# A change to a kernel

A Trainium2 kernel in raw Bass. Each change is traced through the code before it is run; then its result is given, and at the end why.

## The inputs

From the reference program:

~~~python
D_MODEL = 1024
BATCH = 1
SEQ = 256
DEPTH = 2
GRID_W = 64
N_HEADS = 16
HEAD_DIM = D_MODEL // N_HEADS
MAX_WIN_ROWS = 8
WIN_COLS = 16
COL_QBLOCK = 16
COL_BAND = COL_QBLOCK + WIN_COLS
NEG_INF = -1e30
CONV_WIDTH = 3
PEER_HEADS = 8
PEER_N_KEYS = 128
PEER_N_EXPERTS = PEER_N_KEYS * PEER_N_KEYS
PEER_TOPK = 16
PEER_KEY_DIM = 256
PEER_HALF_DIM = PEER_KEY_DIM // 2
PEER_TOK_CHUNK = 128
N_MIXERS = 2
RMS_EPS = 1e-6
HEAD_DIM_2 = 64
ROPE_THETA = 10000.0
NORM_EPS = 1e-6
Q_BLOCK = 128
NEG_INF_2 = -1e30
FORCE_SELECT = 1e9
NSA_HEADS = 8
NSA_KV_GROUPS = 2
NSA_HEADS_PER_GROUP = NSA_HEADS // NSA_KV_GROUPS
NSA_CMP_LEN = 32
NSA_CMP_STRIDE = 16
NSA_SEL_LEN = 64
NSA_SEL_TOPK = 16
NSA_WINDOW = 512
NSA_BRANCHES = 3
MOBA_HEADS = 8
MOBA_BLOCK = 256
MOBA_TOPK = 3
MEM_LEN = 256
MEM_HEADS = 4
RET_HEADS = 4
RET_QK_DIM = D_MODEL // RET_HEADS
RET_V_DIM = 2 * D_MODEL // RET_HEADS
RET_CHUNK = 128
NSA_Q_W = NSA_HEADS * HEAD_DIM_2
NSA_KV_W = NSA_KV_GROUPS * HEAD_DIM_2
def setup_inputs(seed=0):
    out = dict(first_inputs(seed))
    for name, value in second_inputs(seed + 1).items():
        if name != "x":
            out[name + "_2"] = value
    return out
def setup_inputs(seed=0):
    import zlib
    import numpy as np
    out = dict(_drawn_inputs(seed))
    spreads = {}
    factors = {'norm_ffn': 4.047,
     'l0_norm_g_2': 8.0,
     'l0_nsa_gate_b_2': 8.0,
     'l0_cmp_pe_k_2': 8.0,
     'l0_cmp_pe_v_2': 3.538,
     'l1_norm_g_2': 2.773,
     'l1_w_mem_kv_2': 3.07,
     'mem_norm_g_2': 8.0,
     'final_norm_g_2': 2.791}
    for name, (base, spread) in spreads.items():
        noise = np.random.default_rng([zlib.crc32(name.encode()), seed]).standard_normal(out[name].shape)
        drawn = base * np.exp(spread * noise) if base else spread * noise
        out[name] = jnp.asarray(drawn.astype(out[name].dtype))
    for name, factor in factors.items():
        out[name] = (out[name] * factor).astype(out[name].dtype)
    return out
~~~

## The kernel

This version passes the check below. Parts that the changes do not touch are left out, as marked.

~~~python
import math
from contextlib import ExitStack
import numpy as np
import concourse.bass as bass
from concourse import mybir
F32 = mybir.dt.float32
F32R = mybir.dt.float32r
BF16 = mybir.dt.bfloat16
U32 = mybir.dt.uint32
I32 = mybir.dt.int32
ALU = mybir.AluOpType
ACT = mybir.ActivationFunctionType
AX = mybir.AxisListType.X
P = 128
SEQ, D = 256, 1024
TT = SEQ // P
KT = D // P
# ... lines 18 to 23 left out
PEER_HEADS, N_KEYS, TOPK = 8, 128, 16
HP = 2 * PEER_HEADS
# ... lines 26 to 50 left out
WO_TURN, CONV_TURN, EVEN_TURN, ROWS_AFTER, ROWS_EARLY, ROWS_CONV = 30, 6, 2, 7, 2, 3
ARENA = 32768
L_QT, L_KT, L_V, L_BIAS, L_OT, L_PT = 0, 2048, 4096, 6144, 16384, 20480
P_LOW = 16384
P_QT, P_SC, P_KEYS, P_TOP = P_LOW, P_LOW + 4096, P_LOW + 8192, P_LOW + 10240
# ... lines 56 to 66 left out
UNIT = 1024
UKT = 2
RAW, SPLIT = 4, 2
# ... lines 70 to 101 left out
        self.at = {}
        self.bank, self.turn, self.own = [], [], []
        self.filled, self.told = [0] * 8, [0] * 8
        self.next = {ring: 0 for ring in self.RINGS}
    def add(self, name, count=1, own=True, ring="all"):
        for _ in range(count):
            b = self.RINGS[ring][self.next[ring] % len(self.RINGS[ring])]
            self.next[ring] += 1
            self.at.setdefault(name, []).append(len(self.bank))
            self.bank.append(b)
            self.turn.append(self.filled[b])
            self.filled[b] += 1
            self.told[b] += own
            self.own.append(self.told[b] if own else None)
    def of(self, name, k=0):
        return self.at[name][k]
# ... lines 118 to 146 left out
def even_pairs(n, lag=0):
    return [p for p, at in enumerate(EV_AT) if at + lag == n]
ODD_PLAN = {
    (0, 0): [("turn", 2)],
# ... lines 151 to 158 left out
    (10, 0): [("silu", 0), ("z", 0)], (10, 2): [("zT", 1), ("zT", 2)], (10, 3): [("z_low", 1), ("z_low", 2)],
    (11, 0): [("silu", 1), ("z", 1)], (11, 2): [("zT", 3), ("zT", 4)], (11, 3): [("z_low", 3), ("z_low", 4)],
    (12, 0): [("silu", 2), ("z", 2)], (12, 2): [("zT", 5), ("zT", 6)], (12, 3): [("z_low", 5), ("z_low", 6), ("silu", 3)],
    (13, 0): [("z", 3), ("ahead", 3), ("z_low", 7), ("z_low", 8)],
}
ODD_YT = (8, 0, 1, 2, 3, 4, 5, 6, 7)
ODD_LATE = {2: (7, 8)}
# ... lines 166 to 171 stand in the diff
NA_SCALED = 1
NA_JOINED = (20, 22, 24, 27)
NA = [(kind, a) for n in range(QKV_UNITS + 8) for kind, at in (("S", NA_S), ("T", NA_T))
      for a in range(NA_HEADS) if at[a] == n]
def na_steps(n):
    return [k for k, (kind, a) in enumerate(NA) if {"S": NA_S, "T": NA_T}[kind][a] == n]
# ... lines 178 to 181 left out
for _p, _n in enumerate(EV_AT):
    EVEN_PLAN.setdefault((_n // 4, _n % 4), []).insert(0, ("ev", _p))
for _s, _steps in enumerate(OM_STEPS):
    ODD_PLAN.setdefault((5 + (_s + 1) // 4, (_s + 1) % 4), []).extend(_steps)
def build(nc, d, out):
    ctx = ExitStack()
    with ctx:
# ... lines 189 to 196 left out
        def place(name, shape, dt=F32, at=None):
            size = math.prod(shape[1:]) * (2 if dt == BF16 else 4)
            if at is None:
                at = place_at[0]
                place_at[0] += (size + 63) // 64 * 64
            place_of[name] = at
            return nc.alloc_sbuf_tensor_at(name, list(shape), dt, offset=at)
        place_of = {}
        resid = place("resid", [P, TT, D])
        x_both = place("x_both", [P, 2, KT, SEQ], F32R)
        xh, xl = x_both[:, 0], x_both[:, 1]
        raw = place("raw", [P, RAW, UNIT])
        wh, wl = place("wh", [P, SPLIT, UNIT], F32R), place("wl", [P, SPLIT, UNIT], F32R)
        arena = place("arena", [P, ARENA])
        aux = place("aux", [P, 7456])
        ident = place("ident", [P, P])
        gains = place("gains", [P, len(NORMS), KT])
        small = place("small", [P, 64])
        convw = place("convw", [P, KT, 3])
        pos_i = place("pos_i", [P, TT], I32)
        gate_b = place("gate_b", [P, 24])
        pe_k = place("pe_k", [P, CMP_LEN])
        pe_v = place("pe_v", [P, CMP_LEN])
        w2k = place("w2k", [P, 2, HEAD])
        w2v = place("w2v", [P, HEAD])
        ret_stats = place("ret_stats", [P, RET_HEADS * TT, 2])
        bn = place("bn", [P, TT, 6])
        assert place_at[0] <= nc.sbuf_usable_end, (place_at[0], nc.sbuf_usable_end)
        def parts(name, words, tiles):
            size = tiles * SEQ
# ... lines 227 to 232 stand in the diff
        ev_out = parts("ev_out", E_YT, EVEN_OUT // P)
        od_out = [place(f"od_out_{p}", [P, ODD_OUT // P, SEQ], F32R, place_of["arena"] + 4 * words)
                  for p, words in zip("hl", (O_YT, O_YT_LOW))]
        x_in = [xh, xl]
        tail_w = [place(f"tail_w{p}", [P, SPLIT, UNIT], F32R, place_of["arena"] + 4 * (L_TAIL + k * SPLIT * UNIT))
                  for k, p in enumerate("hl")]
        tail_g = [place(f"tail_g{p}", [P, SPLIT, SEQ], F32R, place_of["arena"] + 4 * (L_TAIL + 2 * SPLIT * UNIT + k * SPLIT * SEQ))
                  for k, p in enumerate("hl")]
        warm = place("warm", [P, 512], BF16, place_of["arena"] + 4 * L_PT)
        at = place_of["aux"]
        lanes = place("lanes", [P, N_KEYS], BF16, at)
        at += 2 * N_KEYS
        weight_high = place("weight_high", [P, SEQ], F32, at)
        at += 4 * SEQ
        key_pairs = place("key_pairs", [P, SEQ, 2, 2], BF16, at)
        at += 2 * 4 * SEQ
        rest_pairs = place("rest_pairs", [P, 2, SEQ, 2], BF16, at)
        at += 2 * 4 * SEQ
        onehot = place("onehot", [P, RING, QUAD, 2, N_KEYS], BF16, at)
        at += 2 * RING * QUAD * 2 * N_KEYS
        first = place("first", [P, FIRSTS, 3, QUAD, N_KEYS], BF16, at)
        at += 2 * FIRSTS * 3 * QUAD * N_KEYS
        late = place("late", [P, 2, SEQ], F32, at)
# ... lines 256 to 260 left out
        def view(off, *shape):
            n = math.prod(shape)
            names = "abcd"[:len(shape)]
            v = arena[:, off:off + n]
            if len(shape) == 1:
                return v
            return v.rearrange(f"p ({' '.join(names)}) -> p {' '.join(names)}",
                               **{c: s for c, s in zip(names[1:], shape[1:])})
# ... lines 269 to 276 left out
        J = Jobs()
        units = []
        first_unit, chunk_end = {}, {}
        def weight(name, w, cols, order=None, chunks=None, rows=None):
            first_unit[name], chunk_end[name] = len(units), []
            for c0, n in chunks or [(c * CHUNK, min(CHUNK, cols - c * CHUNK)) for c in order or range(-(-cols // CHUNK))]:
                for k0 in (g * UKT * P for g in rows or range(w.shape[0] // (UKT * P))):
                    units.append((w[k0:k0 + UKT * P, c0:c0 + n].rearrange("(k p) n -> p k n", p=P), UKT, n))
                chunk_end[name].append(len(units))
        def weight_in(name, w, order):
            first_unit[name] = len(units)
            for c, u in order:
                units.append((w[u * UKT * P:(u + 1) * UKT * P, c * CHUNK:(c + 1) * CHUNK].rearrange("(k p) n -> p k n", p=P),
# ... lines 290 to 295 stand in the diff
            first_unit[f"down{layer}"] = len(units)
# ... lines 297 to 307 stand in the diff
        weight("even_in", d["l0_w_in_2"], EVEN_W, chunks=EVEN_COLS)
        weight("even_out", d["l0_w_out_2"], D, rows=EVEN_YT)
        weight("odd_in", d["l1_w_in_2"], ODD_W, ODD_CHUNKS)
        weight("odd_out", d["l1_w_out_2"], D, rows=ODD_YT)
        SEC = [("nsa_s", NSA_HEADS), ("nsa_w", NSA_HEADS), ("moba", MOBA_HEADS), ("mem_e", MEM_HEADS)]
        J.add("norm_attn", 2, ring="other")
        for n in range(QKV_UNITS + 8):
            if n < QKV_UNITS and n % 4 == 0:
                J.add("qkv", 2, own=False, ring="projection")
                J.add("norm_attn", 2 * (n == 0), ring="other")
            elif n == QKV_UNITS:
                J.add("wo", 4, own=False, ring="projection")
            J.add("na", len(na_steps(n)), ring="other")
            J.add("na_oT", NA_JOINED.count(n), ring="other")
# ... lines 322 to 332 stand in the diff
        J.add("norm_conv", 2, ring="projection"); J.add("conv_in", 2, own=False, ring="projection")
        J.add("norm_conv", 2, ring="projection"); J.add("rows_conv", ring="other")
        J.next["projection"] += 2
        J.add("conv_in", 10, own=False, ring="projection")
        J.add("conv_out", 4, own=False, ring="other"); J.add("norm_peer1", 2, ring="projection")
        J.next["projection"] += 2
        query_jobs(1, "other")
        J.add("norm_mem", 4, ring="projection"); J.add("mem0", 2, own=False, ring="projection")
        J.add("norm_even", 4, ring="other"); J.add("mem1", 2, own=False, ring="projection")
        def add_jobs(name, chunks, plan):
            for c in range(chunks + 1):
                if c < chunks:
                    J.add(name, 2, own=False, ring="projection")
                for u in range(KT // UKT):
                    if name == "even_in":
                        J.add("evO", len(even_pairs(4 * c + u, EV_O)), ring="other")
                        J.add("evT", 2 * len(even_pairs(4 * c + u, EV_T)), ring="other")
                    for kind, k in plan.get((c, u), ()):
                        if kind == "ev":
                            J.add("evS", 2, ring="other")
                        elif kind in ("omS", "omT", "omO"):
                            J.add(kind, 1 + (kind != "omO"), ring="other")
# ... lines 355 to 373 left out
        unit_of = {}
# ... lines 375 to 377 left out
        def bank(j):
            return banks[J.bank[j]]
# ... lines 380 to 392 left out
        read = [sem(f"bank{b}_read") for b in range(8)]
        def wait_filled(eng, j):
            if j in unit_of:
                eng.wait_ge(units_used, unit_of[j])
            else:
                eng.wait_ge(filled[J.bank[j]], J.own[j])
        def wait_read(eng, j):
            eng.wait_ge(read[J.bank[j]], J.turn[j] + 1)
# ... lines 401 to 413 left out
        hi_ready, lo_ready = sem("unit_high_ready"), sem("unit_low_ready")
        units_used = sem("units_used")
        x_whole, x_high, x_low = sem("x_whole"), sem("x_high"), sem("x_low")
# ... lines 417 to 458 left out
        def split_groups():
            order, n = {}, 0
# ... lines 461 to 466 left out
        XG = split_groups()
# ... lines 468 to 495 left out
        rows, rows_squared = aux_view(6144, SEQ), aux_view(6400, SEQ)
        x_tmp = aux_view(0, 4, 4 * P)
# ... lines 498 to 587 left out
        def _(sp):
# ... lines 589 to 592 left out
            def load(n):
                src, kts, cols = units[n]
                if n >= RAW:
                    sp.wait_ge(lo_ready, n - RAW + 1)
# ... lines 597 to 599 left out
            for kk, done in enumerate((first_landed, landed[0])):
                sp.dma_start(raw[:, 0, kk * CHUNK:(kk + 1) * CHUNK], units[0][0][:, kk, :]).then_inc(done, 16)
            load_x(1)
            n = 1
            while n < len(units):
# ... lines 605 to 609 left out
                for name in ("w_upT", "w_down"):
                    with sp.Fori(0, N_KEYS // RAW) as i:
                        for k in range(RAW):
                            sp.wait_ge(lo_ready, unit_wait(n + k - RAW + 1, i))
# ... lines 614 to 624 left out
        def _(pool):
# ... lines 626 to 659 left out
            for g in range(4):
                pool.wait_ge(units_used, 1 + 5 * g)
                pool.dma_start(na_bias[:, 4 * g:4 * g + 4], d["na_bias"][:, 4 * g:4 * g + 4])\
                    .then_inc(extra_loaded[f"bias{g}"], 16)
            def dump(name):
                if DEBUG:
                    pool.wait_ge(residual_ready, 4 * RES[name])
                    pool.dma_start(d["dbg"][RES[name] - 1], resid[:]).then_inc(sem("dbg"), 16)
            for layer, done in enumerate(("wo", "conv")):
# ... lines 669 to 674 stand in the diff
                    pool.wait_ge(up_copied, unit_wait(joined(layer, t) + 1, i))
                    pool.tensor_tensor(acts[:, bass.ds(i * 4 + t, 1), :].rearrange("p a b -> p (a b)"), halves[:, 0], halves[:, 1], ALU.add)\
                        .then_inc(up_summed, 1)
                for c0, c1 in SPANS:
                    if together(c0):
                        with pool.Fori(0, (c1 - c0) // 4) as i:
                            for t in range(c0, c0 + 4):
# ... lines 682 to 685 left out
                if layer == 1:
# ... lines 687 to 691 left out
                    pool.wait_ge(units_used, first_unit["down1"] + HALF)
# ... lines 693 to 726 left out
        def _(pe):
            at = [0]
            def take(name, k):
                j = J.of(name, k)
                assert j == at[0], (name, k, j, at[0])
                at[0] += 1
                if J.turn[j]:
                    pe.wait_ge(read[J.bank[j]], J.turn[j])
                return j
            def done(ins, j):
                ins.then_inc(filled[J.bank[j]], 1)
            unit = [0]
            def split_ready(name, n):
                pe.wait_ge(x_low, XG[name] + n)
            def norm(name, src=resid):
                for g in range(4):
                    j = take(f"norm_{name}", g)
                    t, k0 = g % 2, (g // 2) * 4
                    if g < 2:
                        pe.wait_ge(scale_ready, 2 * SCALES.index(name) + t + 1)
# ... lines 747 to 750 left out
            def turn(name, after, groups):
                for g in groups:
                    j = take(f"norm_{name}", g)
                    t, k0 = g % 2, (g // 2) * 4
                    if after:
                        pe.wait_ge(residual_ready, 4 * (RES[after] - 1) + g + 1)
                    elif g == 0:
                        pe.wait_ge(ident_loaded, 16)
                    if not after:
                        pe.wait_ge(x_loaded[g], 16)
                    for k in range(4):
                        last = pe.transpose(bank(j)[:, k * P:(k + 1) * P], resid[:, t, (k0 + k) * P:(k0 + k + 1) * P], ident[:])
                    done(last, j)
            def turn_rows(job, name):
                j = take(job, 0)
                pe.wait_ge(row_scale, ROW_SCALES.index(name) + 1)
                for t in range(TT):
                    last = pe.transpose(bank(j)[:, t * P:(t + 1) * P], token[:, t:t + 1].to_broadcast([P, P]), ident[:])
                done(last, j)
            def norm_parts(name):
                return lambda k0: split_ready(f"norm_{name}", 2 if k0 < 4 else 4)
            def project(name, forms, lhs, tiles=KT, k=0, after=lambda u: None, ready=None, by_bank=False, middle=lambda u: None):
                for form in forms:
                    js = [take(name, k), take(name, k + 1)]
                    k += 2
                    for k0 in range(0, tiles, UKT):
# ... lines 777 to 781 left out
                        if by_bank and k0 + LAST * UKT == tiles:
                            for b in range(2):
                                for i in range(LAST):
                                    w = [t[:, 0:UKT * cols].rearrange("p (k n) -> p k n", k=UKT) for t in unit_parts(n + i)]
                                    for part, xp in ((0, 0), (0, 1), (1, 0)):
                                        if b == 0 and xp == 0:
                                            pe.wait_ge((hi_ready, lo_ready)[part], n + i + 1)
                                        for kk in range(UKT):
                                            kt = k0 + i * UKT + kk
                                            last = pe.matmul(bank(js[b])[:, 0:cols], lhsT=lhs[xp][:, kt, b * P:(b + 1) * P],
                                                             rhs=w[part][:, kk, :], start=False, stop=part == 1 and kt == tiles - 1,
                                                             skip_group_check=True)
                                    if b == 1:
                                        last.then_inc(units_used, 1)
# ... lines 796 to 799 left out
                        for part in range(2):
                            if part:
                                middle(k0 // UKT)
                            if n or part:
                                pe.wait_ge((hi_ready, lo_ready)[part], n + 1)
                            for kk in range(UKT):
                                kt = k0 + kk
                                if n == 0 and part == 0:
                                    pe.wait_ge((first_weights, hi_ready)[kk], 1)
                                for xp in range(2 - part):
# ... lines 810 to 812 left out
                                    for b in range(2):
# ... lines 814 to 822 left out
                                        else:
                                            for m in range(2):
                                                f = dict(flags, start=flags["start"] and m == 0)
                                                last = pe.matmul(bank(js[b])[:, m * 256:(m + 1) * 256],
                                                                 lhsT=x[:, kt, m * P:(m + 1) * P],
                                                                 rhs=w[part][:, kk, 256:512], **f)
                        last.then_inc(units_used, 1)
                        unit[0] += 1
                        after(k0 // UKT)
            def project_in(name, lhs, order, after, ready):
                js = [take(name, k) for k in range(4)]
                tiles = max(u for c, u in order) * UKT + UKT
                for i, (c, u) in enumerate(order):
                    n = unit[0]
                    ready(u * UKT)
                    w = [t[:, n % SPLIT, :].rearrange("p (k n) -> p k n", k=UKT) for t in (wh, wl)]
                    for part in range(2):
                        pe.wait_ge((hi_ready, lo_ready)[part], n + 1)
                        for kk in range(UKT):
                            kt = u * UKT + kk
                            for xp in range(2 - part):
                                for b in range(2):
                                    last = pe.matmul(bank(js[2 * c + b])[:, :], lhsT=lhs[xp][:, kt, b * P:(b + 1) * P],
                                                     rhs=w[part][:, kk, :], start=kt == 0 and part == 0 and xp == 0,
                                                     stop=kt == tiles - 1 and part == 1, skip_group_check=True)
# ... lines 848 to 853 stand in the diff
                _, _, qT, kT, v = na_heads[a]
                if kind == "S":
                    for t in range(TT):
                        last = pe.matmul(bank(j)[:, t * SEQ:(t + 1) * SEQ], lhsT=qT[:, t * P:(t + 1) * P], rhs=kT, start=True, stop=True)
                else:
                    pe.wait_ge(na_weights, a // 2 + 1)
                    for q, (kt, t) in enumerate(weight_tiles("na")):
                        last = pe.transpose(bank(j)[:, q * P:(q + 1) * P], scores_of("na", a)[:, t, kt * P:(kt + 1) * P], ident[:])
                done(last, j)
            def na_outputs(g):
                for a in range(4 * g, 4 * g + 4):
                    wait_read(pe, J.of("na", NA.index(("T", a))))
                for i in range(2):
                    wait_read(pe, J.of("qkv", 2 * (4 + g // 2) + i))
                j = take("na_oT", g)
                for i in range(2):
                    for kt in range(TT):
                        for side in range(2):
                            a = 4 * g + 2 * i + side
                            last = pe.matmul(bank(j)[side * HEAD:(side + 1) * HEAD, i * SEQ:(i + 1) * SEQ], lhsT=na_heads[a][4][kt],
                                             rhs=turned_of("na", a)[:, TT * kt:TT * kt + TT, :].rearrange("p t q -> p (t q)"),
                                             start=kt == 0, stop=kt == TT - 1, skip_group_check=True)
                done(last, j)
            def pair_scores(name, p):
                for i in range(2):
                    j = take(name + "S", 2 * p + i)
                    family, _, qT, kT, v = pair_heads[name][2 * p + i]
                    for t in range(TT):
                        keys = key_tiles(family, t) * P
                        last = pe.matmul(bank(j)[:, t * SEQ:t * SEQ + keys], lhsT=qT[:, t * P:(t + 1) * P],
                                         rhs=kT[:, 0:keys], start=True, stop=True)
                    done(last, j)
            def pair_turned(name, p):
                for i in range(2):
                    n = head_base[name] + 2 * p + i
                    j = take(name + "T", 2 * p + i)
                    pe.wait_ge(weights_ready, n + 1)
                    for q, (kt, t) in enumerate(weight_tiles(pair_heads[name][2 * p][0])):
# ... lines 892 to 894 left out
            def pair_outputs(name, p):
                j = take(name + "O", p)
                for i in range(2):
                    wait_read(pe, turned_at(name, p, i))
                    family, _, qT, kT, v = pair_heads[name][2 * p + i]
                    for t in range(TT):
                        n = key_tiles(family, t)
                        for kt in range(n):
                            last = pe.matmul(bank(j)[:, (i * TT + t) * HEAD:(i * TT + t + 1) * HEAD],
                                             lhsT=turned_of(name, head_base[name] + 2 * p + i)[:, weight_tiles(family).index((kt, t)), :],
# ... lines 905 to 931 stand in the diff
                def up(t, i=0):
                    n, b = u0 + t, t % 2
                    w = [x[:, n % SPLIT, :].rearrange("p (k e) -> p k e", k=KT) for x in (wh, wl)]
                    if t >= 2 and together(t - 2):
                        pe.wait_ge(up_copied, unit_wait(joined(layer, t - 1), i))
                    elif t >= 2:
                        pe.wait_ge(gelu_done, unit_wait(N_KEYS * layer + t - 1, i))
                    if together(t):
                        pe.wait_ge(hi_ready, unit_wait(n + 1, i))
                        for k in range(KT):
                            pe.matmul(banks[b].rearrange("p (a b) -> p a b", a=2), lhsT=w[0][:, k, :], rhs=x_both[:, :, k, :],
                                      start=k == 0, stop=False, skip_group_check=True)
                        pe.wait_ge(lo_ready, unit_wait(n + 1, i))
                        for k in range(KT):
                            last = pe.matmul(banks[b][:, 0:SEQ], lhsT=w[1][:, k, :], rhs=xh[:, k, :], start=False, stop=k == KT - 1,
                                             skip_group_check=True)
                        last.then_inc(units_used, 1)
                        return
                    for part in range(2):
                        pe.wait_ge((hi_ready, lo_ready)[part], unit_wait(n + 1, i))
                        for k in range(KT):
# ... lines 953 to 955 left out
                    last.then_inc(units_used, 1)
                def down(t, i=0, start=False, stop=False):
                    n = d0 + t
                    g = [x[:, t % SPLIT, :] for x in (gh, gl)]
                    for part in range(2):
                        pe.wait_ge((hi_ready, lo_ready)[part], unit_wait(n + 1, i))
# ... lines 962 to 970 left out
                    last.then_inc(units_used, 1)
# ... lines 972 to 1024 left out
                for h, tiles in enumerate((TAIL, TAIL_SECOND)):
                    for t in tiles:
                        g = gated_parts(layer, t)
                        for part, w in enumerate(unit_parts(d0 + t)):
                            if h == 0:
                                pe.wait_ge((hi_ready, lo_ready)[part], d0 + t + 1)
# ... lines 1031 to 1036 left out
                        if h == 1:
                            last.then_inc(units_used, 1)
# ... lines 1039 to 1043 left out
            def even_steps(c, u):
                for kind, k in EVEN_PLAN.get((c, u), ()):
# ... lines 1046 to 1078 left out
                    elif kind == "cmp_S" and k == 0:
                        js = [take("cmp_S", a) for a in range(2)]
# ... lines 1081 to 1243 left out
            for c in range(2):
                project("even_out", "N", ev_out, EVEN_OUT // P, k=2 * c, ready=lambda k0: split_ready("even_yT", k0 // 2 + 1),
                        after=out_unit)
# ... lines 1247 to 1251 left out
            for c in range(2):
                project("odd_out", "N", od_out, ODD_OUT // P, k=2 * c, ready=lambda k0: split_ready("odd_yT", k0 // 2 + 1),
                        after=odd_out_unit, by_bank=c == 1)
            assert at[0] == len(J.bank)
        @block.scalar
        def _(act):
# ... lines 1258 to 1260 left out
            def evac(dst, j, src=None, func=ACT.Copy, scale=1.0):
                wait_filled(act, j)
                act.activation(dst, bank(j)[:, :] if src is None else src, func, scale=scale).then_inc(read[J.bank[j]], 1)
                wait_read(act, j)
            issued = [0]
            def high(n, i=0):
                kts, cols = (1, UNIT) if units[n] is None else units[n][1:]
                act.wait_ge(landed[n % RAW], i * 16 + 16 * (n // RAW + 1))
                if n in free_after:
                    act.wait_ge(units_used, free_after[n])
                elif n >= SPLIT and n not in kept and n not in ending:
                    act.wait_ge(units_used, unit_wait(n - SPLIT + 1, i))
                act.activation(unit_parts(n)[0][:, 0:kts * cols], raw[:, n % RAW, 0:kts * cols], ACT.Copy)\
                    .then_inc(hi_ready, 1)
            def highs(end, ahead=SPLIT):
                while issued[0] < min(end + ahead, len(units)):
                    high(issued[0])
                    issued[0] += 1
            def split_x(name, dst, count_=4, whole=None, some=None):
                for g in range(count_) if some is None else some:
                    n = XG[name] + g
                    if whole is None:
                        j = J.of(name, g)
                        wait_filled(act, j)
                        act.activation(dst[0][:, 2 * g:2 * g + 2, :].rearrange("p a b -> p (a b)"), bank(j)[:, :],
                                       ACT.Copy).then_inc(x_high, 1)
                    else:
                        act.wait_ge(x_whole, whole(g)[0])
                        act.activation(whole(g)[1], whole(g)[2], ACT.Copy).then_inc(x_high, 1)
            def norm_split(name, dst=x_in, some=None):
                t0 = SPLITS.index(name) * 4
                def whole(g):
                    t, k0 = g % 2, (g // 2) * 4
                    return (t0 + g + 1, dst[0][:, k0:k0 + 4, t * P:(t + 1) * P],
                            x_tmp[:, g].rearrange("p (k q) -> p k q", k=4))
                split_x(name if name.startswith("rescaled") else f"norm_{name}", dst, whole=whole, some=some)
            def squared_part(after, p):
                c, t = p // 2, p % 2
                if after:
                    act.wait_ge(residual_ready, 4 * (RES[after] - 1) + p + 1)
# ... lines 1301 to 1320 left out
            def na_step(k):
                kind, a = NA[k]
                if kind == "T":
                    evac(turned_of("na", a).rearrange("p a b -> p (a b)"), J.of("na", k))
# ... lines 1325 to 1336 left out
                        row = scores_of(name, n)[:, t, 0:key_tiles(family, t) * P]
                        ins = act.activation(row, row, ACT.Exp, bias=pair_top[:, n % 4, t:t + 1],
                                             accum_out=sums_of(name, n)[:, t:t + 1])
                    ins.then_inc(weights_ready, 1)
            def pair_turned(name, p):
                for i in range(2):
                    w = len(weight_tiles(pair_heads[name][2 * p][0])) * P
# ... lines 1344 to 1359 stand in the diff
                    t, q = k // 4, k % 4
                    evac(sc[:, t, 4 * q:4 * q + 4, :].rearrange("p a b -> p (a b)"), J.of(f"scores{layer}", k),
                         scale=token[:, t:t + 1])
                u0, d0 = first_unit[f"up{layer}"], first_unit[f"down{layer}"]
                assert issued[0] == u0 + SPLIT
                def gelu(t, i=0):
                    act.wait_ge(units_used, unit_wait(u0 + t + 1, i))
                    dst = acts[:, bass.ds(i * 4 + t, 1), :].rearrange("p a b -> p (a b)")
                    act.activation(dst, banks[t % 2][:, 0:SEQ], ACT.Gelu).then_inc(gelu_done, 1)
                def copy_halves(t, i=0):
                    act.wait_ge(units_used, unit_wait(u0 + t + 1, i))
# ... lines 1371 to 1377 left out
                def two(t, i=0):
                    for k in (t, t + 1):
                        copy_halves(k, i)
                        high(u0 + k + SPLIT, i)
# ... lines 1382 to 1410 left out
                def late_gelu(t):
                    n = QUAD * quads_before(t)
                    act.wait_ge(units_used, u0 + t + 1)
# ... lines 1414 to 1435 left out
                def gated_high(t, i=0):
                    if d0 + t in free_after:
                        act.wait_ge(units_used, free_after[d0 + t])
                    elif (t >= SPLIT or not isinstance(i, int)) and d0 + t not in kept:
                        act.wait_ge(units_used, unit_wait(d0 + t - SPLIT + 1, i))
# ... lines 1441 to 1543 left out
            def first_weights_high(kk, done):
                act.wait_ge((first_landed, landed[0])[kk], 16)
                act.activation(wh[:, 0, kk * CHUNK:(kk + 1) * CHUNK], raw[:, 0, kk * CHUNK:(kk + 1) * CHUNK], ACT.Copy).then_inc(done, 1)
# ... lines 1547 to 1560 left out
            for n in range(QKV_UNITS + 8):
                highs(first_unit["qkv"] + n + 1)
                c = n // 4
                if n % 4 == 3 and c in (4, 5):
                    act.wait_ge(row_scale, ROW_SCALES.index("attn") + 1)
# ... lines 1566 to 1576 left out
            conv = first_unit["conv_in"]
# ... lines 1578 to 1587 left out
            for h in range(2):
# ... lines 1589 to 1593 left out
                for g in range(2 * h, 2 * h + 2):
                    act.wait_ge(conv_ready, g + 1)
                    act.activation(conv_out[0][:, 2 * g:2 * g + 2], view(C_Y, KT, SEQ)[:, 2 * g:2 * g + 2], ACT.Copy)\
                        .then_inc(x_high, 1)
# ... lines 1598 to 1621 left out
            for c in range(len(EVEN_COLS) + 1):
                for u in range(KT // UKT):
                    if c < len(EVEN_COLS):
# ... lines 1625 to 1627 left out
                        if u == KT // UKT - 1:
                            c0, n = EVEN_COLS[c]
                            if c == 0:
                                act.wait_ge(row_scale, ROW_SCALES.index("even") + 1)
# ... lines 1632 to 1637 left out
            for c, cols in enumerate(ODD_CHUNKS):
                for u in range(KT // UKT):
                    highs(first_unit["odd_in"] + KT // UKT * c + u + 1)
                    if u == KT // UKT - 1:
                        if c == 0:
                            act.wait_ge(row_scale, ROW_SCALES.index("odd") + 1)
# ... lines 1644 to 1651 left out
            for t in range(TT):
                squared_part("odd", 2 + t)
                act.wait_ge(row_scale, ROW_SCALES.index("final") + 1 + t)
# ... lines 1655 to 1660 left out
        def _(dve):
# ... lines 1662 to 1667 left out
            def read_out(ins, j):
                ins.then_inc(read[J.bank[j]], 1)
# ... lines 1670 to 1672 left out
            def low(n, i=0):
                kts, cols = (1, UNIT) if units[n] is None else units[n][1:]
                dve.wait_ge(hi_ready, unit_wait(n + 1, i))
                hi, lo = unit_parts(n)
                tt(lo[:, 0:kts * cols], raw[:, n % RAW, 0:kts * cols], hi[:, 0:kts * cols].bitcast(F32), ALU.subtract)\
                    .then_inc(lo_ready, 1)
            def lows(end, ahead=SPLIT):
                while issued[0] < min(end + ahead, len(units)):
                    low(issued[0])
                    issued[0] += 1
            def split_low(name, dst, count_, some=None):
                for g in range(count_) if some is None else some:
                    n, j = XG[name] + g, J.of(name, g)
                    dve.wait_ge(x_high, n + 1)
# ... lines 1687 to 1690 left out
            def row_scales(name):
                dve.wait_ge(row_scale, ROW_SCALES.index(name) + 1)
# ... lines 1693 to 1699 left out
            def whole(name, g):
                j = J.of(f"norm_{name}", g)
                k0 = (g // 2) * 4
# ... lines 1703 to 1707 left out
            def lower(name, g, dst):
                t, k0 = g % 2, (g // 2) * 4
                x0 = XG[name if name.startswith("rescaled") else f"norm_{name}"]
                dve.wait_ge(x_high, x0 + g + 1)
                tell(tt(dst[1][:, k0:k0 + 4, t * P:(t + 1) * P], turned(g),
                        dst[0][:, k0:k0 + 4, t * P:(t + 1) * P].bitcast(F32), ALU.subtract), x_low, x0 + g + 1)
            def rescale(layer, g):
                t, j = g % 2, J.of(f"rows{layer}")
                wait_filled(dve, j)
                rows = bank(j)[:, t * P:(t + 1) * P].unsqueeze(1).to_broadcast([P, 4, P])
# ... lines 1718 to 1752 left out
            def na_scores(steps):
                for a in steps:
                    j = J.of("na", NA.index(("S", a)))
                    wait_filled(dve, j)
                    read_out(stt(scores_of("na", a), bank(j)[:, :].rearrange("p (t k) -> p t k", t=TT), 1.0, na_bias[:, a], ALU.mult, ALU.add), j)
                for a in steps:
                    tell(dve.tensor_reduce(small[:, 8 + (a % 4) * 2:10 + (a % 4) * 2], scores_of("na", a), AX, ALU.max, negate=True),
                         scores_shifted, a + 1)
            def na_scale(p):
                a = 2 * p
                dve.wait_ge(weights_ready, a + 2)
                step(dve.reciprocal(pair_scale, na_sums[:, a:a + 2]))
                weights = na_s[:, a % 6:a % 6 + 2]
# ... lines 1766 to 1780 stand in the diff
                def advance():
                    low(u0 + tile[0])
                    tile[0] += 1
                    spent[0] = 0
                    for t in range(TT):
                        if tile[0] == SUM_TILES[t]:
# ... lines 1787 to 1827 left out
                def after(m):
                    dve.wait_ge(dve_step, m)
# ... lines 1830 to 1874 left out
                for t in range(TT):
# ... lines 1876 to 1909 left out
                    for i in range(2):
# ... lines 1911 to 1913 left out
                        for h0 in range(0, PEER_HEADS, PEER_HEADS // 2):
                            some = by_head[:, h0:h0 + PEER_HEADS // 2]
# ... lines 1916 to 1954 left out
                def gated_low(t, i=0):
# ... lines 1956 to 1958 left out
                    tt(lo, src, hi.bitcast(F32), ALU.subtract).then_inc(g_low, 1)
# ... lines 1960 to 2021 left out
                def add_down(c, t):
                    if c == 0:
                        dve.wait_ge(half_done, layer + 1)
                    else:
                        dve.wait_ge(units_used, d0 + N_KEYS)
# ... lines 2027 to 2079 left out
            for n in range(QKV_UNITS + 8):
# ... lines 2081 to 2093 left out
                if n % 4 == 3 and c < 4:
                    by_token = rows.unsqueeze(1).to_broadcast([P, 2, SEQ])
                    for k in range(2):
                        j, i = J.of("qkv", 2 * c + k), 4 * (c // 2) + 2 * k
                        wait_filled(dve, j)
                        pair = bank(j)[:, :].rearrange("p (a b) -> p a b", a=2)
# ... lines 2100 to 2111 left out
            conv = first_unit["conv_in"]
# ... lines 2113 to 2115 left out
            for h in range(2):
                for k in range(2):
                    lows(conv + 12 * h + 4 + k)
                    wait_read(dve, J.of("conv_in", 6 * h + k))
                    pair = cT[:, 4 * h + 2 * k:4 * h + 2 * k + 2, :]
# ... lines 2121 to 2134 left out
                for k in range(2):
                    g, j = 2 * h + k, J.of("conv_in", 6 * h + 4 + k)
                    pair = y[:, 2 * g:2 * g + 2]
# ... lines 2138 to 2140 left out
                for g in range(2 * h, 2 * h + 2):
                    n = XG["conv"] + g + 1
                    dve.wait_ge(x_high, n)
# ... lines 2144 to 2195 left out
            def even_steps(c, u):
                for kind, k in EVEN_PLAN.get((c, u), ()):
# ... lines 2198 to 2215 left out
                    elif kind == "cmp_blocks":
                        j, kv, pe_sb = J.of("even_T", k), "vk"[k], (pe_v, pe_k)[k]
                        wait_filled(dve, j)
                        for r in range(2):
                            rows = slice(r * HEAD, (r + 1) * HEAD)
# ... lines 2221 to 2296 left out
            def pair_scores(name, p):
                slots = pair_of(ev_s, p)
                for i in range(2):
# ... lines 2300 to 2309 left out
                    ins.then_inc(read[J.bank[j]], 1)
# ... lines 2311 to 2353 left out
            def odd_steps(c, u):
                for kind, k in ODD_PLAN.get((c, u), ()):
# ... lines 2356 to 2375 left out
                    elif kind == "ret_O":
                        js = [J.of("ret_O", TT * k + t) for t in range(TT)]
                        for t in range(TT):
                            wait_filled(dve, js[t])
# ... lines 2380 to 2423 left out
            def sum_squares(t):
                dve.wait_ge(squared, 4 * ROW_SCALES.index("final") + 3 + t)
                stt(small[:, 4 + t:5 + t], small[:, 2 * t:2 * t + 1], D * EPS, small[:, 2 * t + 1:2 * t + 2], ALU.add, ALU.add)\
                    .then_inc(final_summed, 1)
            def scaled(t):
                dve.wait_ge(row_scale, ROW_SCALES.index("final") + 1 + t)
# ... lines 2430 to 2503 left out
~~~

## The check

Each version is built for the chip and then run in the instruction-level simulator with its race detector on. The run must end, and the outputs must be finite and agree with the reference within bounds. A version can fail by a data race, a semaphore race, a deadlock, NaN or inf, wrong values, a read of memory that it has not written, or a refusal by the build. The simulator fills memory that was never written with NaN and refuses most reads of bytes that still belong to an earlier tile.

## Change 1, to the kernel above

~~~diff
--- before.py
+++ after.py
@@ -166,6 +166,7 @@
 CONV_CHUNKS = (2, 4, 0, 3, 5, 1)
 QKV_CHUNKS = (0, 2, 1, 3, 4, 5)
 WO_ORDER = ((0, 0), (1, 0), (0, 1), (1, 1), (0, 2), (0, 3), (1, 2), (1, 3))
+QUERY_ORDER = ((0, 0), (1, 0), (0, 1), (1, 1)) + tuple((c, h) for c in range(2, 8) for h in range(2))
 QKV_UNITS = 24
 NA_S = tuple(9 + a // 2 * 2 for a in range(NA_HEADS))
 NA_T = tuple(NA_S[a] + 2 + a % 2 for a in range(NA_HEADS))
@@ -227,6 +228,7 @@
             return [place(f"{name}_{p}", [P, tiles, SEQ], F32R, place_of["arena"] + 4 * (words + k * size))
                     for k, p in enumerate("hl")]
         x_raw = parts("x_raw", 0, KT)
+        x_raw_both = place("x_raw_both", [P, 2, KT, SEQ], F32R, place_of["arena"])
         na_out = parts("na_out", L_OT, KT)
         conv_out = parts("conv_out", C_YT, KT)
         mem_in_T = parts("mem_in", E_T, KT)
@@ -290,6 +292,11 @@
                               UKT, CHUNK))
             chunk_end[name] = [first_unit[name] + max(i for i, (c, u) in enumerate(order) if c == chunk) + 1
                                for chunk in range(2)]
+        def weight_joined(name, w, order):
+            first_unit[name] = len(units)
+            for c, h in order:
+                units.append((w[h * 4 * P:(h + 1) * 4 * P, c * SEQ:(c + 1) * SEQ].rearrange("(k p) n -> p k n", p=P), 4, SEQ))
+            chunk_end[name] = [first_unit[name] + order.index((c, 1)) + 1 for c in range(8)]
         def experts(layer):
             first_unit[f"up{layer}"] = len(units)
             units.extend([None] * N_KEYS)
@@ -297,11 +304,11 @@
             units.extend([None] * N_KEYS)
         weight("qkv", d["attn_w_qkv"], 3 * D, QKV_CHUNKS)
         weight_in("wo", d["attn_w_o"], WO_ORDER)
-        weight("query0", d["peer_w_query"][0], 2048)
+        weight_joined("query0", d["peer_w_query"][0], QUERY_ORDER)
         experts(0)
         weight("conv_in", d["conv_w_in"], 3 * D, CONV_CHUNKS)
         weight_in("conv_out", d["conv_w_out"], WO_ORDER)
-        weight("query1", d["peer_w_query"][1], 2048)
+        weight_joined("query1", d["peer_w_query"][1], QUERY_ORDER)
         experts(1)
         weight("mem0", d["l0_w_mem_kv_2"], 512)
         weight("mem1", d["l1_w_mem_kv_2"], 512)
@@ -322,11 +329,11 @@
             J.add("rows_attn", n == ROWS_EARLY, ring="other")
             J.add("norm_peer0", 2 * (n == WO_TURN), ring="other")
         def query_jobs(layer, ring):
-            for k in range(4):
-                J.add(f"query{layer}", 2, own=False, ring="projection")
-                if k == 0:
+            for i, (c, h) in enumerate(QUERY_ORDER):
+                J.add(f"query{layer}", 2 * (h == 0), own=False, ring="projection")
+                if i == 0:
                     J.add(f"norm_peer{layer}", 2, ring=ring)
-                elif k == ROWS_AFTER // 4:
+                elif i == ROWS_AFTER:
                     J.add(f"rows{layer}", ring="other")
             J.add(f"scores{layer}", 8, ring="other"); J.add(f"idxT{layer}", 2, ring="other")
         query_jobs(0, "other")
@@ -669,6 +676,11 @@
                 row_scales(f"peer{layer}")
                 pool.dma_start(view(P_KEYS, HP, N_KEYS), d["keysT"][layer])\
                     .then_inc(extra_loaded["keys"], 16)
+                for g in range(4):
+                    t, k0 = g % 2, (g // 2) * 4
+                    pool.wait_ge(x_high, XG[f"rescaled{layer}"] + g + 1)
+                    pool.tensor_tensor(xl[:, k0:k0 + 4, t * P:(t + 1) * P], x_tmp[:, g].rearrange("p (k q) -> p k q", k=4),
+                                       xh[:, k0:k0 + 4, t * P:(t + 1) * P].bitcast(F32), ALU.subtract).then_inc(x_low, 1)
                 pool.wait_ge(x_low, XG[f"rescaled{layer}"] + 4)
                 pool.dma_start(lanes[:], d["c_lanes"].partition_broadcast(P)).then_inc(extra_loaded["lanes"], 16)
                 def sum_halves(t, i=0):
@@ -848,6 +860,28 @@
                     last.then_inc(units_used, 1)
                     unit[0] += 1
                     after(i)
+            def project_joined(name, x, order, after, ready):
+                js = {}
+                for i, (c, h) in enumerate(order):
+                    n = unit[0]
+                    if h == 0:
+                        js[c] = [take(name, 2 * c), take(name, 2 * c + 1)]
+                    ready(4 * h)
+                    w = [t[:, n % SPLIT, :].rearrange("p (k n) -> p k n", k=4) for t in (wh, wl)]
+                    for part in range(2):
+                        pe.wait_ge((hi_ready, lo_ready)[part], n + 1)
+                        for k in range(4):
+                            for m in range(2):
+                                to = bank(js[c][m])
+                                if part == 0:
+                                    pe.matmul(to.rearrange("p (a b) -> p a b", a=2), lhsT=w[0][:, k, m * P:(m + 1) * P],
+                                              rhs=x[:, :, 4 * h + k, :], start=h == 0 and k == 0, stop=False, skip_group_check=True)
+                                else:
+                                    last = pe.matmul(to[:, 0:SEQ], lhsT=w[1][:, k, m * P:(m + 1) * P], rhs=x[:, 0, 4 * h + k, :],
+                                                     start=False, stop=h == 1 and k == 3, skip_group_check=True)
+                    last.then_inc(units_used, 1)
+                    unit[0] += 1
+                    after(i)
             def na_step(k):
                 kind, a = NA[k]
                 j = take("na", k)
@@ -905,27 +939,26 @@
                                              rhs=v[kt], start=(kt == 0), stop=(kt == n - 1))
                 done(last, j)
             def peer(layer):
-                for c in range(4):
-                    def after(u):
-                        if 4 * c + u == 0:
-                            turn(f"peer{layer}", ("wo", "conv")[layer], (2, 3))
-                        elif 4 * c + u == ROWS_AFTER:
-                            turn_rows(f"rows{layer}", f"peer{layer}")
-                    project(f"query{layer}", "T", x_raw, k=2 * c, after=after, ready=norm_parts(f"peer{layer}"))
+                def after(i):
+                    if i == 0:
+                        turn(f"peer{layer}", ("wo", "conv")[layer], (2, 3))
+                    elif i == ROWS_AFTER:
+                        turn_rows(f"rows{layer}", f"peer{layer}")
+                project_joined(f"query{layer}", x_raw_both, QUERY_ORDER, after, norm_parts(f"peer{layer}"))
                 qT = view(P_QT, HP, SEQ)
                 keys = view(P_KEYS, HP, N_KEYS)
                 pe.wait_ge(extra_loaded["keys"], 16 * (layer + 1))
                 for k in range(8):
                     t, q = k // 4, k % 4
                     j = take(f"scores{layer}", k)
-                    for i in range(2):
-                        wait_read(pe, J.of(f"query{layer}", 2 * q + i))
+                    for i in range(4):
+                        wait_read(pe, J.of(f"query{layer}", 4 * q + i))
                     for i in range(4):
                         last = pe.matmul(bank(j)[:, i * P:(i + 1) * P], lhsT=qT[:, 4 * q + i, t * P:(t + 1) * P],
                                          rhs=keys[:, 4 * q + i, :], start=True, stop=True)
                     done(last, j)
                 u0, d0 = first_unit[f"up{layer}"], first_unit[f"down{layer}"]
-                for k in range(4, 8):
+                for k in range(12, 16):
                     wait_read(pe, J.of(f"query{layer}", k))
                 split_ready(f"rescaled{layer}", 4)
                 q0 = QUADS * layer
@@ -1344,16 +1377,13 @@
                     j = turned_at(name, p, i)
                     evac(turned_of(name, head_base[name] + 2 * p + i).rearrange("p a b -> p (a b)")[:, 0:w], j, bank(j)[:, 0:w])
             def peer(layer):
-                qT = view(P_QT, HP, SEQ)
                 query = first_unit[f"query{layer}"]
-                for k in range(8):
-                    if k == 4:
-                        norm_split(f"rescaled{layer}", some=(0, 1))
-                        for ahead in (2, 3, 4):
-                            highs(query + ROWS_AFTER + ahead)
-                        norm_split(f"rescaled{layer}", some=(2, 3))
-                    highs(unit_of[J.of(f"query{layer}", k)])
-                    evac(qT[:, 2 * k:2 * k + 2, :].rearrange("p a b -> p (a b)"), J.of(f"query{layer}", k))
+                highs(query + ROWS_AFTER + 1)
+                norm_split(f"rescaled{layer}", some=(0, 1))
+                for ahead in (2, 3, 4):
+                    highs(query + ROWS_AFTER + ahead)
+                norm_split(f"rescaled{layer}", some=(2, 3))
+                highs(first_unit[f"up{layer}"])
                 sc = view(P_SC, TT, HP, N_KEYS)
                 act.wait_ge(row_scale, ROW_SCALES.index(f"peer{layer}") + 1)
                 for k in range(8):
@@ -1766,15 +1796,25 @@
                 tell(tt(weights, weights, pair_scale.unsqueeze(3).to_broadcast([P, 2, TT, SEQ]), ALU.mult), na_weights, p + 1)
             def peer(layer):
                 u0, d0 = first_unit[f"up{layer}"], first_unit[f"down{layer}"]
-                at = first_unit[f"query{layer}"] + ROWS_AFTER + 1
-                lows(at)
+                qT, query = view(P_QT, HP, SEQ), first_unit[f"query{layer}"]
+                summed_to = [0]
+                def queries(end):
+                    for n in range(summed_to[0] + 1, end + 1):
+                        if query + n in chunk_end[f"query{layer}"]:
+                            c = chunk_end[f"query{layer}"].index(query + n)
+                            for k in (2 * c, 2 * c + 1):
+                                j = J.of(f"query{layer}", k)
+                                wait_filled(dve, j)
+                                dve.tensor_reduce(qT[:, k, :], bank(j)[:, :].rearrange("p (a b) -> p b a", a=2), AX, ALU.add).then_inc(read[J.bank[j]], 1)
+                        lows(query + n)
+                    summed_to[0] = end
+                queries(ROWS_AFTER + 1)
                 for pair in ((0, 1), (2, 3)):
                     for g in pair:
                         rescale(layer, g)
-                    lows(at + 1 + pair[0])
-                    for g in pair:
-                        lower(f"rescaled{layer}", g, x_in)
-                    lows(at + 2 + pair[0])
+                    queries(ROWS_AFTER + 2 + pair[0])
+                    queries(ROWS_AFTER + 3 + pair[0])
+                queries(len(QUERY_ORDER))
                 lows(u0)
                 sc = view(P_SC, TT, HP, N_KEYS)
                 spent, tile, turned_to = [0], [SPLIT], [0]
~~~

### Trace

1. Hunks in order.
- `QUERY_ORDER`: 16 pairs (c, h).
- `x_raw_both`: F32R alias of arena words 0..4095, over `x_raw`.
- `weight_joined`: units of 4 × 256 words, `chunk_end` with 8 entries.
- `query0` and `query1` use it.
- `query_jobs`: 16 query jobs per layer in ring "projection".
- Pool: four subtracts into `xl`, waiting on `x_high`, incrementing `x_low`.
- PE `project_joined`: banks, `hi_ready`, `lo_ready`, `units_used`.
- PE `peer`: `wait_read` indices become 4q+i and 12..15.
- ACT `peer`: query `evac` removed, `highs` regrouped.
- DVE `peer`: `queries` reduces each bank into `qT`; `lower("rescaled")` removed.

2. Units and shapes. 16 units of 4·256 = 1024 words = `UNIT`; the old count was 4 chunks × 4 units = 16, so `first_unit` is unchanged. With q the first query unit, `chunk_end` = q+3, q+4, q+6, q+8, … q+16. `parts("x_raw", 0, KT)` puts high at word 0 and low at word 2048, which is index 0 and 1 of `x_raw_both`. The high matmul streams `x[:, :, 4h+k, :]`, 2×256 = 512 columns, one bank, the same shape as the `together` matmul in `up`. `start` is true only at h=0, k=0, over the whole bank; the low matmul adds into columns 0:256. Summing the two halves gives wh·xh + wl·xh + wh·xl, feature tile 2c+m = k, matching `qT[:, k, :]`.

3. Job order. `query_jobs` adds i=0: two query jobs, two `norm_peer`; i=1: two query; i=4, 6, 8, …: two each; `rows` after i=7. PE takes in that order: `take` at h==0, `after(0)` turns groups 2 and 3, `after(7)` takes `rows`. The assert in `take` holds. `RINGS` and the filling of `unit_of` are left out. Each layer adds 8 more projection jobs; c=0 and c=1 are open together, four banks, as in `project_in`.

4. Bank hand-over. DVE waits `wait_filled`, reduces, increments `read`. PE's `take` waits `read >= turn`. For c=2 (i=4) the banks of c=0 are needed: DVE reduces them at n=3, after `units_used >= q+3`, having issued lows through q+3 at n=2. PE finishes unit q+2 with those. c=3 (i=6) needs c=1, reduced at n=4. c=7 (i=14) needs c=5, reduced at n=12, which needs unit q+11, whose low came at n=10. No cycle on this path. The scores wait `wait_read` on all four tiles 4q..4q+3 before reading `qT`. The reduce takes one PSUM input on VectorE, which is legal.

5. ACT against DVE around the rescale. ACT `highs(q+8)` issues through q+9, which needs `units_used >= q+8`. DVE `queries(8)` issues lows through q+9, then `rescale` 0 and 1 need `rows`, turned after unit q+7 once pool's `row_scales` has run. ACT splits groups 0, 1, issues highs q+10..q+12, then waits for groups 2, 3. DVE `queries(9)`, `queries(10)` need highs q+10, q+11, both issued before that wait. `rescale` 2, 3 follow; `queries(11)` needs q+12, issued; `queries(12)` reduces c=5 and needs high q+13, issued after split 2, 3, which no longer wait on anything later. This ordering closes.

6. Pool operands. `xl`, `xh` and `x_tmp` are all SBUF, all start at partition 0. `x_tmp[:, g]` is written by DVE `rescale`, then ACT waits `x_whole` and writes `xh`, incrementing `x_high`; pool waits `x_high >= XG+g+1`, which orders both reads. The four writes cover disjoint regions (g=0: k 0:4, tokens 0:128; g=3: k 4:8, tokens 128:256), so the lack of a barrier between consecutive Pool instructions, stated in the Trainium skill's GPSIMD Engine Reference, does no harm to data. The output dtype is F32R on GpSimd; the Trainium skill does not say that GpSimd refuses it, and this remains a possible build refusal.

7. `x_low` now has two incrementers. Are pool's increments ordered after DVE's four for `norm_peer`? Pool's first waits `x_high >= XG[rescaled]+1`, which follows `rescale` on DVE, after `rows` filled, which PE turns after i=7. PE passed `split_ready(norm_peer, 4)` at i=2 (`ready(4)`), so `x_low` had reached XG[norm_peer]+4 earlier. The PE wait for +2 at i=0 and +4 at i=2 precede the increments through that chain. `split_groups` is partly left out. PE's `split_ready(rescaled, 4)` and pool's own wait need all four. Later DVE increments (`norm_conv`, `norm_mem`) come in or after the expert phase, which PE enters only past that wait.

8. Waits that leave with `lower`. It held `dve.wait_ge(x_high, x0+g+1)` and `tell(..., x_low, x0+g+1)`; the body of `tell` is left out. DVE is thus no longer directly ordered after ACT's and pool's reads of `x_tmp`, which is `aux_view(0, 4, 512)`, aux words 0..2047. That range aliases `lanes` (words 0..63), `weight_high` (64..319), `key_pairs` (320..831), `rest_pairs` (832..1343) and the start of `onehot`. Who writes these next? `lanes`: the pool DMA, after `pool.wait_ge(x_low, XG+4)`, closed. The others belong to DVE's top-k stage, lines left out.

9. Is DVE ordered after pool by another route? After `lows(u0)`, which issues through u0+1, `advance` calls `low(u0+2)`, waiting `hi_ready >= u0+3`. ACT `high(u0+2)` waits `units_used >= u0+1`, so up unit 0 is done, and PE issues it only after `split_ready(rescaled, 4)`. From the first `advance` on, DVE is therefore ordered after all four pool subtracts. `key_pairs` and `weight_high` need finished top-k results of both scores and the turned indices, far more work than one tile's budget `spent`; anything using `lanes` needs its DMA, also past the `x_low` wait. Where the first `advance` falls relative to the first write into aux is in the omitted lines, and no printed line shows a write ahead of it.

10. Waits that leave with the ACT `evac`. ACT's score `evac` writes `sc` at P_SC after `wait_filled` on the scores, which follow all query matmuls. `assert issued[0] == u0 + SPLIT` holds after `highs(first_unit["up"])`. The writes to `qT` at words 16384..20479 move to DVE; this is `L_OT`, where `na_out` sits, read by PE in `wo` before the query units, and the first reduce waits `units_used >= q+3`, which covers those matmuls. The PE wait on jobs 12..15 before `up` frees the four last projection banks, and earlier turns precede them on the same `read` counters.

11. Shared port. Pool's subtract and DVE's `low`, with two SBUF inputs, block each other for an instruction, per the Trainium skill's SBUF — State Buffer page; that costs time only.

12. Weighing. No fault is certain on the printed lines. The possible ones, in order of meeting: a build refusal of the F32R output on GpSimd or of `unit_of` for 16 jobs; then a race of DVE's aux writes against pool's reads of `x_tmp`. That last is the riskiest new access, and it is closed by `split_ready(f"rescaled{layer}", 4)` on PE through `low(u0 + tile[0])`, with `pool.wait_ge(x_low, XG[...] + 4)` guarding `lanes`. The version is expected to pass.

Verdict before the run: it passes the check (chance of passing: 62 in 100).

### Result

The version read memory that it had not written, or went out of bounds.

~~~text
RuntimeError: Attempt to read data for sbuf tensor x_raw_both_70 (id: 27) accessed memory that's potentially conflicting with
  - x_raw_h_68 (line 204, 
~~~

## Trying a fix

The message, cut after "line 204,", says that a read through `x_raw_both_70` met bytes that belong to `x_raw_h_68`. Line 204 belongs to that earlier tensor: it lies in `place`, so it names no use. `parts("x_raw", 0, KT)` allocates two tensors, at arena words 0 and 2048. The new `x_raw_both` is a third allocation over words 0 to 4095. The splits of the raw norm write through the old `x_raw` names, likely in left-out calls; `project_joined` then reads `x[:, :, 4 * h + k, :]` through the new one, which nothing has written. The values are in place, but they belong to another tensor. Step 2 checked the addresses only. A repair must give writers and joined readers one allocation. Making `x_raw` two slices of `x_raw_both`, as `xh, xl` are of `x_both`, does it for both halves and both layers. No other new allocation is printed.

~~~diff
--- before.py
+++ after.py
@@ -228,6 +228,6 @@
             return [place(f"{name}_{p}", [P, tiles, SEQ], F32R, place_of["arena"] + 4 * (words + k * size))
                     for k, p in enumerate("hl")]
-        x_raw = parts("x_raw", 0, KT)
         x_raw_both = place("x_raw_both", [P, 2, KT, SEQ], F32R, place_of["arena"])
+        x_raw = [x_raw_both[:, 0], x_raw_both[:, 1]]
         na_out = parts("na_out", L_OT, KT)
         conv_out = parts("conv_out", C_YT, KT)
~~~

Every write through `x_raw[0]` or `x_raw[1]` now belongs to `x_raw_both`, at the same words 0 and 2048, so the joined read finds its own data. No space is added. The helpers already take such slices as `x_in`. What may still show is a fault the first stop hid: pool's F32R subtract, its shared `x_low` count, or DVE's reuse of `x_tmp` bytes before pool has read them. The traced orders speak for a pass. Chance of passing: 72 in 100.

The patched version passed the check.

The pass confirms the shared allocation: all refusals are gone, including any for the low half and for layer 1. Addresses, instructions and waits stay as they were, so the patch only quiets the check's account of ownership while the program does the same. It gives up nothing of the change. That the writers use the `x_raw` names was a guess at left-out calls, fitting the message. The patched version was not run on a chip.

## Why change 1 failed

The rule comes from the check: the simulator refuses most reads of bytes that still belong to another tile, even where both tiles start at the same address. Before the change, `project(f"query{layer}", "T", x_raw, ...)` read through the `x_raw` names, which by the message are the ones written, so writer and reader shared one allocation.

By the code only the checker objects: the addresses coincide, and `split_ready` orders the reads behind `x_low` (chip not run).

The trace in hindsight. Step 2 went wrong: "`parts("x_raw", 0, KT)` puts high at word 0 and low at word 2048, which is index 0 and 1 of `x_raw_both`." The arithmetic is right, but the step took equal addresses to be enough and never asked who writes under the new name. Step 1 had already called it an alias. Step 2 also compared the matmul with the `together` one, whose `x_both` is written through its own slices `xh` and `xl`. Step 12's "No fault is certain on the printed lines" is therefore false.

Step 4's hand-over assumes a four-bank ring, which is left out. Step 9's "far more work than one tile's budget" guesses at omitted lines, and step 12's "it is closed by" rests on that guess. The other suspects, GpSimd's F32R output, `unit_of` for 16 jobs and the `x_tmp` race, stand unchanged in the patched version. The build and the simulator accepted them.

To carry over. When a change places a new tensor over bytes that existing tensors occupy, check that the bytes of each read through it were last written under the new name or a slice of it. Matching offsets and correct waits alone do not satisfy the simulator.
